# A change to a kernel

A Trainium2 kernel in raw Bass for eight cores. Each change is traced through the code before it is run; then its result is given, and at the end why.

## The inputs

From the reference program:

~~~python
D_MODEL = 1024
BATCH = 4
SEQ = 8192
DEPTH = 1
CHUNK = 64
D_MIX = D_MODEL
D_MLSTM = D_MIX // 2
N_MLSTM_HEADS = 4
DH_MLSTM = D_MLSTM // N_MLSTM_HEADS
CONV_W = 4
D_GMLP = D_MIX - D_MLSTM
N_GMLP_GROUPS = 8
DG_GMLP = D_GMLP // N_GMLP_GROUPS
GMLP_BLOCK = 128
D_IN = 4 * D_MLSTM + 2 * N_MLSTM_HEADS + 2 * D_GMLP
N_EXPERT_GROUPS = 4
EXPERTS_PER_GROUP = 8
N_EXPERTS = N_EXPERT_GROUPS * EXPERTS_PER_GROUP
TOP_K = 2
D_FF_EXPERT = 512
MOE_BLOCK = 128
EPS = 1e-6
def setup_inputs(seed: int = 0) -> dict:
    key = jax.random.key(seed)
    ks = jax.random.split(key, 20)
    f32 = jnp.float32
    nrm = lambda k, shape, scale: jax.random.normal(k, shape, f32) * scale
    return {
        "x": nrm(ks[0], (BATCH, SEQ, D_MODEL), 1.0),
        "norm1_g": 1.0 + nrm(ks[1], (DEPTH, D_MODEL), 0.02),
        "w_in": nrm(ks[2], (DEPTH, D_MODEL, D_IN), D_MODEL ** -0.5),
        "conv_qk": nrm(ks[3], (DEPTH, CONV_W, 2 * D_MLSTM), CONV_W ** -0.5),
        "b_igate": nrm(ks[4], (DEPTH, N_MLSTM_HEADS), 0.1),
        "b_fgate": jnp.linspace(3.0, 6.0, N_MLSTM_HEADS, dtype=f32)[None, :] + nrm(ks[5], (DEPTH, N_MLSTM_HEADS), 0.1),
        "g_mlstm_out": 1.0 + nrm(ks[6], (DEPTH, D_MLSTM), 0.02),
        "g_gmlp_v": 1.0 + nrm(ks[7], (DEPTH, D_GMLP), 0.02),
        "w_spatial": nrm(ks[8], (DEPTH, N_GMLP_GROUPS, GMLP_BLOCK, GMLP_BLOCK), 0.5 * GMLP_BLOCK ** -0.5),
        "b_spatial": 1.0 + nrm(ks[9], (DEPTH, N_GMLP_GROUPS, GMLP_BLOCK), 0.01),
        "g_gmlp_out": 1.0 + nrm(ks[10], (DEPTH, D_GMLP), 0.02),
        "w_out": nrm(ks[11], (DEPTH, D_MIX, D_MODEL), D_MIX ** -0.5),
        "norm2_g": 1.0 + nrm(ks[12], (DEPTH, D_MODEL), 0.02),
        "w_router_group": nrm(ks[13], (DEPTH, D_MODEL, N_EXPERT_GROUPS), D_MODEL ** -0.5),
        "b_router_group": nrm(ks[14], (DEPTH, N_EXPERT_GROUPS), 0.01),
        "w_router_expert": nrm(ks[15], (DEPTH, D_MODEL, N_EXPERTS), D_MODEL ** -0.5),
        "b_router_expert": nrm(ks[16], (DEPTH, N_EXPERTS), 0.01),
        "w_gate": nrm(ks[17], (DEPTH, N_EXPERTS, D_MODEL, D_FF_EXPERT), D_MODEL ** -0.5),
        "w_up": nrm(ks[18], (DEPTH, N_EXPERTS, D_MODEL, D_FF_EXPERT), D_MODEL ** -0.5),
        "w_down": nrm(ks[19], (DEPTH, N_EXPERTS, D_FF_EXPERT, D_MODEL), D_FF_EXPERT ** -0.5),
        "final_g": 1.0 + nrm(jax.random.fold_in(key, 99), (D_MODEL,), 0.02),
    }
~~~

## The kernel

This version passes the check below. Parts that the changes do not touch are left out, as marked.

~~~python
import contextlib
import numpy as np
import concourse.bass as bass
import concourse.mybir as mybir
from concourse.bass_utils import run_bass_kernel_spmd
F32 = mybir.dt.float32
BF16 = mybir.dt.bfloat16
I32 = mybir.dt.int32
AF = mybir.ActivationFunctionType
ALU = mybir.AluOpType
AX = mybir.AxisListType
D = 1024
EPS = 1e-6
NE = 32
NPRE = 8
NST = 8
NSUP = NPRE + NST
# ... lines 18 to 27 left out
C32 Csb G_pe H_pe L_pe M_pe N_pe O_pe S_pe U_pe Up_pe V_pe Y_pe bsp c_eps c_out c_rs c_sq c_y cnt_pe conv den eps fg g1 g_exp g_pe gate
gb_pe gocol gt gu gv h1 h1_st0 h1_st1 h1_st2 hT_pe h_rs h_sq halo hid hidT idsT_pe kcast kt_pe ktm ld_const ld_fg ld_g1 ld_h0 ld_h1 ld_hp
ld_hx ld_ids ld_r0 ld_r1 ld_r2 ld_s0 ld_s1 ld_d0 ld_d1 ld_d2 ld_d3 ld_w0 ld_w1 ld_w2 ld_w3 ld_wsp ld_x0 ld_x1 ld_x2 ld_xs0 ld_xs1 ld_xs2 ld_xs3 ld_xs4 ld_xs5 ld_y0
ld_y1 ld_y2 ld_y3 ld_y4 ld_y5 ld_y6 ld_y7 lg m_e nqa og out_st0 out_st1 out_st2 out_st3 plan plan_row plan_w plan_x q_halo q_pe q_tap qh_pe
qk r_ex r_pe route scat setup_b setup_dve setup_pool sg smask spl sq ssy u_pe v_pe v_rs v_sq ve vn w wcast wconv0 wconv1 wconv2 wconv3
woffT_pe wspT wspT_pe wsp_mask x2 x2T x2T_pe x2_st0 x2_st1 xT xT_pe x_rs x_sq xn xsT xsT_pe y yT yT_pe y_a y_b y_rs y_st0 y_st1 y_st2 y_st3
zero_st zeroed
""".split()
GATE = ["gsb", "a_tm", "cum", "tot", "amax"] + ["mst"] * 12 + ["rwd0", "rhs_g", "rhs_d", "gb", "e0", "dn0"]
# ... lines 37 to 41 left out
def gate_step(h, name):
    return NGATE * h + GATE.index(name) + 1
def route_step(g, name):
    return NROUTE * (g - NPRE) + ROUTE.index(name) + 1
def build():
# ... lines 47 to 50 left out
    x_pre = din("x_pre", [NPRE * 512, D])
# ... lines 52 to 73 left out
    with contextlib.ExitStack() as st:
# ... lines 75 to 92 left out
        br_b = sa([128, 36], F32, "br_b")
# ... lines 94 to 103 left out
        wspT = sa([128, 8, 128], BF16, "wspT")
        wr_f = sa([128, 8, 36], F32, "wr_f")
        wr_b = sa([128, 8, 36], BF16, "wr_b")
# ... lines 107 to 110 left out
        bsp_k = sa([128, 128], BF16, "bsp_k")
        ind_k = sa([128, 512], BF16, "ind_k")
# ... lines 113 to 155 left out
        vn = sa([128, 512], BF16, "vn")
# ... lines 157 to 163 left out
        xn2T = sa([128, 8, 128], BF16, "xn2T")
        lg4 = [sa([128, 4, 36], F32, f"lg4_{i}") for i in range(2)]
# ... lines 166 to 192 left out
        pf = [st.enter_context(nc.psum_tensor(f"pf{i}", [128, 512], F32)) for i in range(6)]
        Bx, By = ptr
        Bq, Bs, Bo, Bu, Bv = pf[0:2], pf[2], pf[3], pf[4], pf[5]
        NTP = 4 * NPRE
        NTA = 4 * NSUP
        def is_main(t):
            return NTP <= t < NTA
        def chans(h):
            return [4, 5, 6, 7, 0, 1, 2, 3] if h >= NPRE else [4, 5, 6, 7]
        def first_chunk(h):
            return 4 * h if h < NPRE else NTP + 8 * (h - NPRE)
        def chunks_of(T):
            h, j = (T + 1) // 4 + 1, (T + 1) % 4
            if h >= NSUP:
                return []
            per = len(chans(h)) // 4
            return [(first_chunk(h) + per * j + i, chans(h)[per * j + i]) for i in range(per)]
        def chunks_through(T):
            h, j = (T + 1) // 4 + 1, (T + 1) % 4
            if h >= NSUP:
                return first_chunk(NSUP)
            return first_chunk(h) + len(chans(h)) // 4 * (j + 1)
        def sums_bank(h):
            return Bu if h == 0 else Bq[0] if h > NPRE else Bq[1]
        def key_bank(T):
# ... lines 218 to 223 stand in the diff
            return s[f"ld_x{t % NXB}"], 16 * (t // NXB + 1)
        def ld_r(m):
            return s[f"ld_r{m % 3}"], 16 * (m // 3 + 1)
        def piece(i):
            kc, part = i % 8, i // 8
            rows = slice(kc * 128, (kc + 1) * 128)
            if part == 0:
                return w_in.ap()[rows, 0:512], wqk[:, kc, 0:512], g1col[:, kc:kc + 1], 512
            if part == 1:
                return w_in.ap()[rows, 1536:2048], wvo[:, kc, 512:1024], g1col[:, kc:kc + 1], 512
            if part == 2:
                return w_in.ap()[rows, 2056:3080], wuv[:, kc, :], g1col[:, kc:kc + 1], 1024
            return w_out.ap()[rows, :], wout[:, kc, :], gocol[:, kc:kc + 1], 1024
# ... lines 237 to 239 left out
        def sync_a(e):
# ... lines 241 to 249 left out
            for kc in range(8):
                e.wait_ge(s["kcast"], max(0, kc - 1))
                e.dma_start(out=stage[kc % 2][:], in_=w_in.ap()[kc * 128:(kc + 1) * 128, 512:1536]).then_inc(s[f"ld_s{kc % 2}"], 16)
                if kc == 1:
                    load_x(2)
                if kc == 3:
# ... lines 256 to 259 left out
                if kc == 5:
# ... lines 261 to 265 left out
            row_bc(br_b, b_r, 36)
# ... lines 267 to 281 left out
            for T in range(NTA + 2):
                if T + 12 < NTA:
# ... lines 284 to 286 left out
                if is_main(T):
# ... lines 288 to 295 left out
        def pool_a(e):
# ... lines 297 to 299 left out
            e.memset(ind_k[:], 0.0).then_inc(s["setup_pool"], 1)
# ... lines 301 to 305 left out
            for q in range(3):
                if q:
                    e.wait_ge(s["setup_pool"], 8 + q)
                e.affine_select(out=ind_k[:].rearrange("p (g c) -> p g c", g=8), in_=ind_k[:].rearrange("p (g c) -> p g c", g=8), pattern=[[-1, 8], [0, 64]],
# ... lines 310 to 320 left out
            def rsqrt(out, ss, n, eps):
                nonlocal n_eps
                e.tensor_scalar(out=ss, in0=ss, scalar1=eps, scalar2=None, op0=ALU.add).then_inc(s["eps"], 1)
# ... lines 324 to 334 left out
            def scatter_ids(m):
                e.wait_ge(s["route"], route_step(NPRE + m // 4, "dst"))
# ... lines 337 to 343 left out
            for T in range(NTA + 2):
                m = T - NTP
                if is_main(T):
                    e.wait_ge(s["v_sq"], m + 1)
                    e.wait_ge(s["vn"], m)
                    rsqrt(rsv[:], ssv[:], 1, EPS * 512).then_inc(s["v_rs"], 1)
                if T < NTA:
                    convert(n)
                    n += 1
                if T + 11 < NTA:
                    x_rs(T + 11)
                if is_main(T):
                    convert(n)
                    n += 1
                if is_main(T - 1):
                    e.wait_ge(s["ssy"], 3 * m)
                    e.wait_ge(s["y"], max(0, 2 * m - 4))
                    e.tensor_scalar(out=ssy[:, 4:12], in0=ssy[:, 4:12], scalar1=EPS * 64, scalar2=None, op0=ALU.add).then_inc(s["eps"], 1)
# ... lines 362 to 364 left out
                if is_main(T):
                    convert(n)
                    n += 1
                if is_main(T - 2):
# ... lines 369 to 378 left out
        def tensor_a(e):
            def x_transposed(t):
                e.wait_ge(s["xn"], t + 1)
                e.wait_ge(s["xT"], t)
                if is_main(t - 10):
                    e.wait_ge(s["ktm"], t - 9)
                for c in range(8):
                    ins = e.transpose(out=Bx[:, c * 128:(c + 1) * 128], in_=xn[t % 2][:, c * 128:(c + 1) * 128], identity=ident_b[:])
                ins.then_inc(s["xT_pe"], 1)
            def project(T, k, ch):
                h = (T + 1) // 4 + 1
                m = T - NTP
                e.wait_ge(s["xT"], 4 * h + 4)
                e.wait_ge(s["q_tap"], max(0, k - 1))
                if 0 < T < NTP and T % 4 == 2:
                    e.wait_ge(s["gate"], gate_step((T + 2) // 4, "amax"))
                if m > 0 and k % 2 == 0:
                    e.wait_ge(s["w"], 2 * m - 1)
                    e.wait_ge(s["nqa"], 2 * m - 1)
                if m > 0 and k % 2 == 1:
                    e.wait_ge(s["gt"], m)
                for kc in range(8):
                    ins = e.matmul(out=Bq[k % 2][:], lhsT=wqk[:, kc, ch * 128:(ch + 1) * 128], rhs=xT[h % 3][:, kc, :], start=(kc == 0), stop=(kc == 7))
                ins.then_inc(s["q_pe"], 1)
            def small_read(T):
                g, j = T // 4, T % 4
                if j == 1 and g + 1 < NSUP:
                    e.wait_ge(s["gate"], gate_step(g + 1, "tot"))
                if j == 2 and g + 1 < NSUP:
                    e.wait_ge(s["gate"], gate_step(g + 1, "gb"))
                if j == 3 and g + 2 < NSUP:
                    e.wait_ge(s["gate"], gate_step(g + 2, "gsb"))
            def gates(h):
                e.wait_ge(s["xT"], 4 * h + 4)
                e.wait_ge(s["gate"], NGATE * h)
                e.wait_ge(s["og"], max(0, 4 * h - 4 - NTP))
                for j in range(4):
                    for kc in range(8):
                        ins = e.matmul(out=Bo[:, j * 8:(j + 1) * 8], lhsT=xT[h % 3][:, kc, j * 128:(j + 1) * 128], rhs=wif[:, kc, :], start=(kc == 0), stop=(kc == 7))
                ins.then_inc(s["g_pe"], 1)
            def gate_sums(T, h):
                rows = sums_bank(h)
                e.wait_ge(s["spl"], 2 * h + 2)
# ... lines 422 to 428 stand in the diff
                    e.matmul(out=rows[0:4, c * 128:(c + 1) * 128], lhsT=gsb[:, c, 0:4], rhs=ident_f[:], start=True, stop=False)
                    ins = e.matmul(out=rows[0:4, c * 128:(c + 1) * 128], lhsT=spl[:, c, :], rhs=triu_f[:], start=False, stop=True)
                ins.then_inc(s["r_pe"], 1)
            def gate_spread(h):
                e.wait_ge(s["gate"], gate_step(h, "rhs_d"))
                e.wait_ge(s["og"], max(0, 4 * h - 1 - NTP))
                e.matmul(out=Bo[:, 64:96], lhsT=ones_f[0:4, :], rhs=rhs8[:].rearrange("p c g -> p (c g)"), start=True, stop=True).then_inc(s["gb_pe"], 1)
            def q_halo():
                for i in range(4):
                    for kc in range(8):
                        ins = e.matmul(out=Bo[:, 96 + 3 * i:99 + 3 * i], lhsT=wqk[:, kc, i * 128:(i + 1) * 128], rhs=xT[(NPRE - 1) % 3][:, kc, 509:512], start=(kc == 0), stop=(kc == 7))
                ins.then_inc(s["qh_pe"], 1)
            def logits(t):
                m = t - NTP
                e.wait_ge(s["x2T"], m + 1)
# ... lines 444 to 450 stand in the diff
                e.wait_ge(s["q_tap"], chunks_of(4 * g + 10)[0][0] + 1 if chunks_of(4 * g + 10) else first_chunk(NSUP))
                e.wait_ge(s["nqa"], min(2 * NT, 2 * (4 * g + 9 - NTP) + 2))
                for j in range(4):
                    for i in range(j):
                        e.matmul(out=Bq[0][:, 128 + 32 * j:160 + 32 * j], lhsT=ones_b[:], rhs=ind_b[:, i, :], start=(i == 0), stop=False)
                    e.matmul(out=Bq[0][:, 128 + 32 * j:160 + 32 * j], lhsT=lstr_b[:], rhs=ind_b[:, j, :], start=(j == 0), stop=True)
                for i in range(4):
                    ins = e.matmul(out=Bq[0][:, 256:288], lhsT=ones_b[:], rhs=ind_b[:, i, :], start=(i == 0), stop=(i == 3))
                ins.then_inc(s["cnt_pe"], 1)
            def values(T):
                x, cols = xcols(T)
                m = T - NTP
                e.wait_ge(s["xT"], T + 1)
# ... lines 464 to 469 stand in the diff
            def keys(T):
                _, cols = xcols(T)
                h = T // 4
                e.wait_ge(s["qk"], first_chunk(h) + 4)
                e.wait_ge(s["ktm"], T)
                if is_main(T):
                    e.wait_ge(s["xT"], min(NTA, T + 10))
                for c in range(4):
                    ins = e.transpose(out=key_bank(T)[:, c * 128:(c + 1) * 128], in_=qkT[h % 2][:, 4 + c, cols], identity=ident_b[:])
                ins.then_inc(s["kt_pe"], 1)
            def gmlp_v(T):
# ... lines 481 to 486 left out
                for kc in range(8):
                    ins = e.matmul(out=Bv[:], lhsT=x[:, kc, cols], rhs=wuv[:, kc, 512:1024], start=(kc == 0), stop=(kc == 7))
                ins.then_inc(s["v_pe"], 1)
            def gmlp_u(T):
# ... lines 491 to 493 left out
                for kc in range(8):
                    ins = e.matmul(out=Bu[:], lhsT=x[:, kc, cols], rhs=wuv[:, kc, 0:512], start=(kc == 0), stop=(kc == 7))
                ins.then_inc(s["u_pe"], 1)
            def out_gate(T):
# ... lines 498 to 503 left out
                for kc in range(8):
                    ins = e.matmul(out=Bo[:], lhsT=x[:, kc, cols], rhs=wvo[:, kc, 512:1024], start=(kc == 0), stop=(kc == 7))
                ins.then_inc(s["O_pe"], 1)
            def scores(T):
# ... lines 508 to 511 left out
                for c in range(4):
                    ins = e.matmul(out=Bs[:, c * 128:(c + 1) * 128], lhsT=q[:, 4 + c, cols], rhs=q[:, c, cols], start=True, stop=True)
# ... lines 514 to 522 left out
            def numer(T):
# ... lines 524 to 528 left out
                e.wait_ge(s["q_tap"], chunks_through(T))
                if T % 4 == 1 and T // 4 + 1 < NSUP:
                    e.wait_ge(s["gate"], gate_step(T // 4 + 1, "amax"))
                if T % 4 == 2 and T // 4 - 2 >= NPRE:
                    e.wait_ge(s["route"], route_step(T // 4 - 2, "base"))
                for hp, bank in ((0, Bq[0]), (1, Bo)):
# ... lines 535 to 551 left out
                m = t - NTP
                e.wait_ge(s["x2"], m + 1)
                e.wait_ge(s["yT"], min(NT, m + 2))
                for c in range(8):
                    ins = e.transpose(out=By[:, c * 128:(c + 1) * 128], in_=xn2t[m % 2][:, c * 128:(c + 1) * 128], identity=ident_b[:])
                ins.then_inc(s["x2T_pe"], 1)
            def update(T):
                e.wait_ge(s["ktm"], T + 1)
                e.wait_ge(s["ve"], 2 * T + 2)
                e.wait_ge(s["C32"], 4 * T)
# ... lines 562 to 568 stand in the diff
                    for hh in range(2):
                        c = 2 * hp + hh
                        ins = e.matmul(out=banks[hp][:, hh * 129:(hh + 1) * 129], lhsT=ktm[:, c, :], rhs=ve[:, c, :], start=True, stop=True)
                    ins.then_inc(s["U_pe"], 1)
            def mix(T):
                m = T - NTP
# ... lines 575 to 582 stand in the diff
            for t in range(9):
                x_transposed(t)
            e.wait_ge(s["kcast"], 9)
            e.wait_ge(s["setup_pool"], SETUP_POOL)
            gates(0)
            first = [(k, 4 + k) for k in range(4)]
            project(-4, *first[0])
            gate_sums(0, 0)
            project(-4, *first[1])
            gate_spread(0)
            gates(1)
            project(-4, *first[2])
            project(-4, *first[3])
            project(-1, *chunks_of(-1)[0])
            e.wait_ge(s["wsp_mask"], 1)
            for half in range(2):
                e.wait_ge(s["gate"], gate_step(0, "amax"))
                for c in range(4):
                    ins = e.transpose(out=(Bu, Bv)[half][:, c * 128:(c + 1) * 128], in_=wsp_f[:, half * 4 + c, :], identity=ident_f[:])
                ins.then_inc(s["wspT_pe"], 1)
            e.wait_ge(s["wspT"], 2)
            e.wait_ge(s["setup_dve"], SETUP_DVE)
            e.wait_ge(s["bsp"], 7)
            def small(T):
                g, j = T // 4, T % 4
                if T == NTP - 5:
                    e.wait_ge(s["wcast"], 8)
# ... lines 610 to 617 stand in the diff
                    gate_spread(g + 1)
                if j == 3 and g + 2 < NSUP:
                    gates(g + 2)
                if j == 2 and g - 2 >= NPRE:
                    count(g - 2)
# ... lines 623 to 636 stand in the diff
                    x_transposed(T + 9)
# ... lines 638 to 643 stand in the diff
                    gmlp_u(T)
                if is_main(T - 2):
                    y_transposed(T - 2)
                if is_main(T - 1):
                    mix(T - 1)
                if T < NTA:
                    values(T)
                if now:
                    project(T, *now[0])
                if T < NTA:
                    keys(T)
                    out_gate(T)
                if is_main(T - 2):
                    project_out(T - 2, 0)
                if T < NTA:
                    scores(T)
                if is_main(T - 3):
# ... lines 661 to 666 stand in the diff
            count(NSUP - 1)
        def scalar_a(e):
            def x_sq(t):
                e.wait_ge(*ld_x(t))
                e.wait_ge(s["x_rs"], max(0, t - 3))
                e.wait_ge(s["x_sq"], t)
                e.activation(out=junk[:], in_=xb[t % NXB][:], func=AF.Square, accum_out=ssx[:, t % 4:t % 4 + 1]).then_inc(s["x_sq"], 1)
            def xT_copy(t):
                x, cols = xcols(t)
                e.wait_ge(s["xT_pe"], t + 1)
                e.copy(out=x[:, :, cols], in_=Bx[:].rearrange("p (c t) -> p c t", c=8)).then_inc(s["xT"], 1)
            def taps(k, ch):
                e.wait_ge(s["q_pe"], k + 1)
                e.wait_ge(s["conv"], 3 * max(0, k - 1))
                e.wait_ge(s["halo"], max(0, 2 * k - 2))
                e.copy(out=pre[k % 2][:, 3:515], in_=Bq[k % 2][:])
                e.wait_ge(s["qk"], max(0, k - 1))
                e.mul(cacc[k % 2][:], Bq[k % 2][:], cw[:, 3, ch:ch + 1]).then_inc(s["q_tap"], 1)
# ... lines 685 to 688 left out
            def softplus(h):
                e.wait_ge(s["gate"], gate_step(h, "gsb"))
# ... lines 691 to 694 left out
            def gate_exps(h):
                p = h % 2
                e.wait_ge(s["gate"], gate_step(h, "dn0"))
                e.wait_ge(s["C32"], max(0, 16 * (h - 1)))
                e.wait_ge(s["ve"], max(0, 8 * (h - 1)))
                e.wait_ge(s["den"], max(0, 8 * (h - 1 - NPRE)))
# ... lines 701 to 707 left out
            def episode(g):
# ... lines 709 to 713 left out
                if g - 1 >= NPRE:
                    route_exps(g - 1)
                e.preload_act_table_set("gelu_apprx_tanh_and_others")
            def gelu_v(T):
                m = T - NTP
                e.wait_ge(s["v_pe"], m + 1)
                e.wait_ge(s["vn"], m)
# ... lines 721 to 756 left out
            def x2_copy(t):
# ... lines 758 to 760 left out
                e.copy(out=xn2T[:].rearrange("p c t -> p (c t)"), in_=By[:]).then_inc(s["x2T"], 1)
# ... lines 762 to 775 left out
            def cast(i):
                _, dst, col, n = piece(i)
                e.wait_ge(s[f"ld_s{i % 2}"], 16 * (4 + i // 2 + 1))
                if i >= 24:
                    e.wait_ge(s["gocol"], 2)
                e.mul(dst, stage[i % 2][:, 0:n], col).then_inc(s["wcast"], 1)
# ... lines 782 to 785 left out
            for kc in range(8):
                e.wait_ge(s[f"ld_s{kc % 2}"], 16 * (kc // 2 + 1))
                e.mul(wqk[:, kc, 512:1024], stage[kc % 2][:, 0:512], g1col[:, kc:kc + 1])
                e.mul(wvo[:, kc, 0:512], stage[kc % 2][:, 512:1024], g1col[:, kc:kc + 1]).then_inc(s["kcast"], 1)
            e.wait_ge(s["ld_const"], 16 * NCONST)
            for kc in range(8):
                ins = e.mul(wif[:, kc, :], wif_f[:, kc, :], g1col[:, kc:kc + 1])
# ... lines 793 to 800 left out
            taps(0, 4)
            taps(1, 5)
            softplus(1)
            gate_exps(0)
            e.preload_act_table_set("gelu_apprx_tanh_and_others")
            silu_tanh(0)
            silu_tanh(1)
            taps(2, 6)
            taps(3, 7)
            silu_tanh(2)
            silu_tanh(3)
            taps(*chunks_of(-1)[0])
            for T in range(NTP):
# ... lines 814 to 826 stand in the diff
                now = chunks_of(T)
                last = chunks_of(T - 1)
                if T + 9 < NTA:
                    xT_copy(T + 9)
                if T < NTA:
                    gelu_v(T)
                if last:
                    silu_tanh(last[-1][0])
                if T < NTA:
                    state_copy(T)
                if is_main(T - 1):
                    w_sq(T - 1)
                if is_main(T - 2):
                    y_copy(T - 2)
                if T + 11 < NTA:
                    x_sq(T + 11)
                if T < NTA:
                    gelu_u(T)
                if is_main(T - 1):
                    gt_sq(T - 1)
                if now:
                    taps(*now[0])
                if T < NTA:
                    keys_copy(T)
                    out_gate(T)
                if now:
                    silu_tanh(now[0][0])
                if is_main(T - 3):
                    x2_copy(T - 3)
                if is_main(T - 2):
                    h_sq(T - 2)
                if now:
                    taps(*now[1])
# ... lines 860 to 867 left out
        def vector_a(e):
# ... lines 869 to 873 left out
            def gate_in(h):
# ... lines 875 to 877 left out
                e.wait_ge(s["gate"], NGATE * h)
                e.tensor_tensor(out=gsb[:], in0=Bo[:, 0:32].rearrange("p (c g) -> p c g", c=4), in1=bif_b[:].unsqueeze(1).broadcast_to([128, 4, 8]), op=ALU.add).then_inc(s["gate"], 1)
            def gate_scan(h):
                e.wait_ge(s["r_pe"], h + 1)
                e.wait_ge(s["gb_pe"], h)
                e.wait_ge(s["gate"], gate_step(h, "gsb"))
                e.tensor_tensor(out=a_tm[:], in0=gsb[:, :, 0:4], in1=Bo[:, 32:48].rearrange("p (c h) -> p c h", c=4), op=ALU.add).then_inc(s["gate"], 1)
                e.tensor_copy(out=cum_sb[:], in_=Bo[:, 32:48].rearrange("p (c h) -> p c h", c=4)).then_inc(s["gate"], 1)
                e.tensor_copy(out=rw[:, 4:8], in_=Bo[0:4, 48:52]).then_inc(s["gate"], 1)
                e.tensor_reduce(out=rw[:, 0:4], in_=sums_bank(h)[0:4, :].rearrange("p (c l) -> p c l", c=4), axis=AX.X, op=ALU.max).then_inc(s["gate"], 1)
                n = gate_step(h, "amax")
                for c in range(4):
                    e.wait_ge(s["gate"], n)
                    e.tensor_copy(out=rw[:, 12 + c:13 + c], in_=m_st[:]).then_inc(s["gate"], 1)
                    e.tensor_tensor(out=rw[:, 8 + c:9 + c], in0=m_st[:], in1=rw[:, c:c + 1], op=ALU.max).then_inc(s["gate"], 1)
                    e.wait_ge(s["gate"], n + 2)
                    e.tensor_tensor(out=m_st[:], in0=rw[:, 8 + c:9 + c], in1=rw[:, 4 + c:5 + c], op=ALU.subtract).then_inc(s["gate"], 1)
                    n += 3
                e.wait_ge(s["gate"], n)
                e.tensor_tensor(out=rw[:, 16:20], in0=rw[:, 12:16], in1=rw[:, 8:12], op=ALU.subtract).then_inc(s["gate"], 1)
                e.tensor_tensor(out=rhs8[:, :, 0:4], in0=ident_f[0:4, 0:4].unsqueeze(1).broadcast_to([4, 4, 4]), in1=rw[:, 8:12].unsqueeze(2).broadcast_to([4, 4, 4]), op=ALU.mult).then_inc(s["gate"], 1)
                e.wait_ge(s["gate"], gate_step(h, "rwd0"))
                e.tensor_tensor(out=rhs8[:, :, 4:8], in0=ident_f[0:4, 0:4].unsqueeze(1).broadcast_to([4, 4, 4]), in1=rw[:, 16:20].unsqueeze(2).broadcast_to([4, 4, 4]), op=ALU.mult).then_inc(s["gate"], 1)
            def gate_out(h):
                e.wait_ge(s["gb_pe"], h + 1)
                e.wait_ge(s["g_exp"], 3 * h)
                e.tensor_copy(out=gb_sb[:], in_=Bo[:, 64:96].rearrange("p (c g) -> p c g", c=4)).then_inc(s["gate"], 1)
                e.wait_ge(s["gate"], gate_step(h, "gb"))
                e.tensor_tensor(out=e0_tm[:], in0=a_tm[:], in1=gb_sb[:, :, 0:4], op=ALU.subtract).then_inc(s["gate"], 1)
                e.tensor_tensor(out=dn0_tm[:], in0=cum_sb[:], in1=gb_sb[:, :, 0:4], op=ALU.subtract).then_inc(s["gate"], 1)
            def values(T):
# ... lines 909 to 913 left out
                e.tensor_tensor(out=ve[:, :, 0:128], in0=Bs[:].rearrange("p (h d) -> p h d", h=4), in1=e_tm[g % 2][:, j, :].unsqueeze(2).broadcast_to([128, 4, 128]), op=ALU.mult).then_inc(s["ve"], 1)
                e.tensor_copy(out=ve[:, :, 128:129], in_=e_tm[g % 2][:, j, :].unsqueeze(2)).then_inc(s["ve"], 1)
            def conv(k, ch):
# ... lines 917 to 920 left out
                e.wait_ge(s["q_tap"], k + 1)
                e.wait_ge(s["halo"], 2 * k + 1)
                e.tensor_copy(out=halo[:, ch, :], in_=p[:, 512:515]).then_inc(s["halo"], 1)
                for t in range(3):
                    e.wait_ge(s["conv"], 3 * k + t)
                    e.scalar_tensor_tensor(out=ca[:], in0=p[:, t:t + 512], scalar=cw[:, t, ch:ch + 1], in1=ca[:], op0=ALU.mult, op1=ALU.add).then_inc(s["conv"], 1)
            def silu_mul(k, ch, h):
# ... lines 928 to 933 left out
                e.scalar_tensor_tensor(out=qkT[h % 2][:, ch, :], in0=sg[k % 2][:], scalar=1.0, in1=cacc[k % 2][:], op0=ALU.add, op1=ALU.mult).then_inc(s["qk"], 1)
            def mask(T):
# ... lines 936 to 938 left out
                e.tensor_tensor(out=smask[:], in0=Bs[:].rearrange("p (h l) -> p h l", h=4), in1=triu_f[:].unsqueeze(1).broadcast_to([128, 4, 128]), op=ALU.mult).then_inc(s["smask"], 1)
            def v_norm(T):
# ... lines 941 to 944 left out
                e.scalar_tensor_tensor(out=vn[:], in0=gv[:], scalar=rsv[:, 0:1], in1=ggv_b[:], op0=ALU.mult, op1=ALU.mult).then_inc(s["vn"], 1)
            def weigh(T):
# ... lines 947 to 949 left out
                for hp, bank in ((0, Bq[0]), (1, Bo)):
                    e.wait_ge(s["N_pe"], 2 * m + hp + 1)
                    e.scalar_tensor_tensor(out=wt[m % 2][:, 2 * hp:2 * hp + 2, :], in0=og[:, 256 * hp:256 * hp + 256].rearrange("p (h d) -> p h d", h=2), scalar=1.0,
                                           in1=bank[:, 0:258].rearrange("p (h d) -> p h d", h=2)[:, :, 0:128], op0=ALU.add, op1=ALU.mult).then_inc(s["w"], 1)
            def denominators(T):
                g, j, m = T // 4, T % 4, T - NTP
                e.wait_ge(s["den"], 2 * m)
                for hp, bank in ((0, Bq[0]), (1, Bo)):
# ... lines 958 to 965 left out
            def w_sum(T):
# ... lines 967 to 969 left out
                e.tensor_reduce(out=ssy[:, 0:4], in_=sq[:, 0:512].rearrange("p (h d) -> p h d", h=4), axis=AX.X, op=ALU.add).then_inc(s["ssy"], 1)
                e.wait_ge(s["ssy"], 3 * m + 1)
                e.wait_ge(s["den"], 2 * m + 2)
                e.scalar_tensor_tensor(out=ssy[:, 0:4], in0=den[:], scalar=512 * EPS, in1=ssy[:, 0:4], op0=ALU.mult, op1=ALU.add).then_inc(s["ssy"], 1)
            def gt_sum(T):
                m = T - NTP
                e.wait_ge(s["sq"], 2 * m + 2)
                e.tensor_reduce(out=ssy[:, 4:12], in_=sq[:, 512:1024].rearrange("p (g c) -> p g c", g=8), axis=AX.X, op=ALU.add).then_inc(s["ssy"], 1)
            def state(T):
                g, j, m = T // 4, T % 4, T - NTP
                banks = update_banks(T)
                e.wait_ge(s["C32"], 4 * T)
                e.wait_ge(s["g_exp"], 3 * g + 2)
                if is_main(T):
                    e.wait_ge(s["Csb"], 4 * m + 4)
                for hp in range(2):
                    e.wait_ge(s["U_pe"], 2 * T + hp + 1)
                    for hh in range(2):
                        c = 2 * hp + hh
                        e.scalar_tensor_tensor(out=C32[:, c, :], in0=C32[:, c, :], scalar=dec[g % 2][:, j, c:c + 1], in1=banks[hp][:, hh * 129:(hh + 1) * 129], op0=ALU.mult, op1=ALU.add).then_inc(s["C32"], 1)
            def gated(T):
# ... lines 991 to 994 left out
                e.tensor_tensor(out=gt[m % 2][:].rearrange("p g c -> p (g c)"), in0=Bq[1][:], in1=gu[:], op=ALU.mult).then_inc(s["gt"], 1)
# ... lines 996 to 1003 left out
            def residual(t, half):
# ... lines 1005 to 1008 left out
                e.tensor_tensor(out=hs, in0=(Bv, Bu)[half][:], in1=hs, op=ALU.add).then_inc(s["h1"], 1)
            def x2_norm(t):
                m = t - NTP
                e.wait_ge(s["h_rs"], m + 1)
                e.wait_ge(s["h1"], 2 * m + 2)
                e.wait_ge(s[f"x2_st{m % 2}"], 16 * (m // 2))
                e.wait_ge(s["x2T_pe"], max(0, m - 1))
                e.scalar_tensor_tensor(out=xn2t[m % 2][:], in0=h1b[m % 3][:], scalar=rsh[:, 0:1], in1=g2_b[:], op0=ALU.mult, op1=ALU.mult).then_inc(s["x2"], 1)
            def logits(t):
                m = t - NTP
# ... lines 1019 to 1025 stand in the diff
                e.wait_ge(s["lg"], 4 * (g - NPRE) + 4)
                e.wait_ge(s["route"], route_step(g, "r_max") - 1)
                e.wait_ge(s["r_ex"], 2 * (g - NPRE))
                e.tensor_reduce(out=rmax[:], in_=lg[:, :, 0:4], axis=AX.X, op=ALU.max).then_inc(s["route"], 1)
                at("r_max")
                e.tensor_tensor(out=req[:], in0=lg[:, :, 0:4], in1=rmax[:].unsqueeze(2).broadcast_to([128, 4, 4]), op=ALU.is_equal).then_inc(s["route"], 1)
                e.tensor_tensor(out=rdg[:], in0=lg[:, :, 0:4], in1=rmax[:].unsqueeze(2).broadcast_to([128, 4, 4]), op=ALU.subtract).then_inc(s["route"], 1)
                at("r_eq")
                e.tensor_tensor(out=rmsk[:], in0=lg[:, :, 4:36].rearrange("p t (g j) -> p t g j", g=4), in1=req[:].unsqueeze(3).broadcast_to([128, 4, 4, 8]), op=ALU.mult).then_inc(s["route"], 1)
                at("r_msk")
                e.tensor_reduce(out=le8[:], in_=rmsk[:].rearrange("p t g j -> p t j g"), axis=AX.X, op=ALU.add).then_inc(s["route"], 1)
# ... lines 1037 to 1041 left out
                e.scalar_tensor_tensor(out=le8[:], in0=re1[:], scalar=-1e30, in1=le8[:], op0=ALU.mult, op1=ALU.add).then_inc(s["route"], 1)
# ... lines 1043 to 1047 left out
            def route_weights(g):
                m = 4 * (g - NPRE)
                at = lambda name: e.wait_ge(s["route"], route_step(g, name))
                at("r_e2")
                e.wait_ge(s["cnt_pe"], g - NPRE)
# ... lines 1053 to 1055 left out
                e.tensor_tensor(out=ind_b[:], in0=E1[:], in1=E2[:], op=ALU.add).then_inc(s["route"], 1)
                e.wait_ge(s["r_ex"], 2 * (g - NPRE) + 2)
                e.tensor_reduce(out=rz[:], in_=rex[:, :, 0:4], axis=AX.X, op=ALU.add).then_inc(s["route"], 1)
                e.tensor_scalar(out=rp[:, :, 0], in0=rex[:, :, 4], scalar1=1.0, scalar2=None, op0=ALU.add).then_inc(s["route"], 1)
# ... lines 1060 to 1065 left out
            def route_places(g):
                m = 4 * (g - NPRE)
                at = lambda name: e.wait_ge(s["route"], route_step(g, name))
                e.wait_ge(s["cnt_pe"], g - NPRE + 1)
                at("r_w2")
                e.tensor_tensor(out=posf[:], in0=Bq[0][:, 128:256].rearrange("p (t x) -> p t x", t=4), in1=base_b[:].unsqueeze(1).broadcast_to([128, 4, 32]), op=ALU.add).then_inc(s["route"], 1)
                at("pos")
                e.tensor_tensor(out=base_b[:], in0=Bq[0][:, 256:288], in1=base_b[:], op=ALU.add).then_inc(s["route"], 1)
# ... lines 1074 to 1076 left out
                e.tensor_reduce(out=dstf[:, 0, m:m + 4], in_=t32[:], axis=AX.X, op=ALU.add).then_inc(s["route"], 1)
                at("t_b")
                e.tensor_reduce(out=dstf[:, 1, m:m + 4], in_=posf[:], axis=AX.X, op=ALU.add).then_inc(s["route"], 1)
# ... lines 1080 to 1091 left out
            e.tensor_copy(out=wr_b[:], in_=wr_f[:]).then_inc(s["setup_dve"], 1)
# ... lines 1093 to 1097 left out
            for out, in0, in1 in ((bsp_k[:], bsp_f[:], None), (bsp_d[:], bsp_f[:], bsp_k[:]), (bsp_t[:], bsp_d[:], None), (bsp_d[:], bsp_d[:], bsp_t[:]),
                                  (bsp_k[32:40, :], bsp_t[32:40, :], None), (bsp_t[:], bsp_d[:], None), (bsp_k[64:72, :], bsp_t[64:72, :], None)):
# ... lines 1100 to 1118 left out
            conv(3, 7)
            silu_mul(2, 6, 0)
            silu_mul(3, 7, 0)
            for half in range(2):
                e.wait_ge(s["wspT_pe"], half + 1)
                e.tensor_copy(out=wspT[:, half * 4:(half + 1) * 4, :].rearrange("p a b -> p (a b)"), in_=(Bu, Bv)[half][:]).then_inc(s["wspT"], 1)
            e.wait_ge(s["gocol"], 4)
            def small(T):
                g, j = T // 4, T % 4
                if T == NTP - 5:
# ... lines 1129 to 1136 stand in the diff
                    if g - 2 >= NPRE:
                        route_weights(g - 2)
                if j == 2:
                    if 1 <= g + 1 < NSUP:
                        gate_out(g + 1)
                    if g - 2 >= NPRE:
                        route_places(g - 2)
                if j == 3:
                    if g + 2 < NSUP:
                        gate_in(g + 2)
                    if NPRE <= g - 1 < NSUP - 1:
                        route_top(g - 1)
            for T in range(NTP):
# ... lines 1150 to 1157 stand in the diff
                if len(now) > 1:
                    conv(*now[0])
                    silu_mul(*now[0], (T + 1) // 4 + 1)
                small(T)
            for T in range(NTP, NTA + 3):
                now = chunks_of(T)
# ... lines 1164 to 1171 stand in the diff
                if last:
                    silu_mul(*last[-1], T // 4 + 1)
                if is_main(T - 1):
                    w_sum(T - 1)
                    gated(T - 1)
                if T < NTA:
                    v_norm(T)
                if is_main(T - 3):
                    x2_norm(T - 3)
                if T < NTA:
                    values(T)
                if is_main(T - 1):
                    gt_sum(T - 1)
                if T + 10 < NTA:
                    x_norm(T + 10)
                if now:
                    conv(*now[0])
                if is_main(T - 1):
                    y_out(T - 1)
                if is_main(T - 2):
                    residual(T - 2, 0)
                if T < NTA:
                    mask(T)
                if now:
# ... lines 1196 to 1201 stand in the diff
            route_places(NSUP - 1)
        with nc.Block() as block:
            block.sync(sync_a)
            block.gpsimd(pool_a)
            block.tensor(tensor_a)
            block.scalar(scalar_a)
            block.vector(vector_a)
        stA.close()
        stB = contextlib.ExitStack()
        def sbb(shape, dt, name):
# ... lines 1212 to 1283 left out
        def pool_b(e):
# ... lines 1285 to 1340 left out
            for ti in range(NT):
                f = fs[:, ti % 2:ti % 2 + 1]
                e.wait_ge(s["c_sq"], ti + 1)
                e.tensor_scalar(out=f, in0=f, scalar1=EPS * D, scalar2=None, op0=ALU.add).then_inc(s["c_eps"], 1)
# ... lines 1345 to 1351 left out
        def tensor_b(e):
# ... lines 1353 to 1357 left out
            def x_transposed(t):
                e.wait_ge(*ld_xs(t))
                e.wait_ge(s["xsT"], t)
                for kc in range(8):
                    ins = e.transpose(out=ptr[0][:, kc * 128:(kc + 1) * 128], in_=xs[t % NXS][:, kc * 128:(kc + 1) * 128], identity=ident_b[:])
                ins.then_inc(s["xsT_pe"], 1)
            def gate(t):
# ... lines 1365 to 1370 left out
                for kc in range(8):
                    ins = e.matmul(out=pf[w][:], lhsT=xsT[w][:, kc, :], rhs=wb[:, kc * 1024:kc * 1024 + 512], start=(kc == 0), stop=(kc == 7))
                ins.then_inc(s["G_pe"], 1)
            def up(t):
# ... lines 1375 to 1377 left out
                for kc in range(8):
                    ins = e.matmul(out=pf[2 + w][:], lhsT=xsT[w][:, kc, :], rhs=wb[:, kc * 1024 + 512:(kc + 1) * 1024], start=(kc == 0), stop=(kc == 7))
# ... lines 1380 to 1398 left out
            gate(0)
            up(0)
            for t in range(NBLK):
                if t + 1 < NBLK:
                    gate(t + 1)
# ... lines 1404 to 1438 left out
        def vector_b(e):
# ... lines 1440 to 1450 left out
            step(e.tensor_scalar(out=cnt, in0=cnt, scalar1=1.0 / 128, scalar2=63.5 / 128, op0=ALU.mult, op1=ALU.add))
            step(e.tensor_copy(out=pl_i[:], in_=cnt))
            step(e.tensor_copy(out=nbf, in_=pl_i[:]))
            step(e.tensor_tensor_scan(out=end, data0=nbf, data1=nbf, initial=0.0, op0=ALU.add, op1=ALU.bypass))
# ... lines 1455 to 1458 left out
            step(e.tensor_reduce(out=e_b, in_=le_e, axis=AX.X, op=ALU.add))
            step(e.scalar_tensor_tensor(out=le_b, in0=beg, scalar=p128[:, 0:1], in1=le_e, op0=ALU.is_le, op1=ALU.subtract))
            step(e.tensor_tensor(out=le_b, in0=le_b, in1=val, op=ALU.mult))
            step(e.tensor_reduce(out=rel, in_=le_b, axis=AX.X, op=ALU.add))
            step(e.tensor_scalar(out=none, in0=e_b, scalar1=float(NE), scalar2=BIGI, op0=ALU.is_equal, op1=ALU.mult))
            step(e.scalar_tensor_tensor(out=rel, in0=rel, scalar=p128[:, 0:1], in1=none, op0=ALU.add, op1=ALU.add))
# ... lines 1465 to 1467 left out
            step(e.tensor_scalar(out=le_p, in0=end, scalar1=1.0, scalar2=p128[:, 0:1], op0=ALU.add, op1=ALU.is_le))
            step(e.tensor_reduce(out=e_p, in_=le_p, axis=AX.X, op=ALU.add))
            step(e.scalar_tensor_tensor(out=new, in0=e_p, scalar=e_b, in1=head, op0=ALU.not_equal, op1=ALU.max))
            step(e.tensor_scalar(out=new, in0=new, scalar1=-BIGI, scalar2=BIGI, op0=ALU.mult, op1=ALU.add))
            step(e.tensor_scalar(out=woff, in0=e_b, scalar1=float(NE - 1), scalar2=128.0, op0=ALU.min, op1=ALU.mult))
            step(e.tensor_tensor(out=woff, in0=woff, in1=new, op=ALU.add))
            step(e.tensor_scalar(out=wof[:], in0=lane[:], scalar1=woff, scalar2=None, op0=ALU.add))
# ... lines 1475 to 1481 left out
            step(e.tensor_tensor(out=xf[:, 2, :], in0=xf[:, 0, :], in1=v, op=ALU.add))
            step(e.tensor_tensor(out=xf[:, 2, :], in0=xf[:, 2, :], in1=xf[:, 1, :], op=ALU.add))
# ... lines 1484 to 1504 left out
            def weigh(ti):
# ... lines 1506 to 1508 left out
                e.scalar_tensor_tensor(out=h, in0=yc[ti % NYC][0][:], scalar=pw[:, ti, 2:3], in1=h, op0=ALU.mult, op1=ALU.add).then_inc(s["c_y"], 1)
                e.wait_ge(s["c_y"], 2 * ti + 1)
                e.scalar_tensor_tensor(out=h, in0=yc[ti % NYC][1][:], scalar=pw[:, ti, 3:4], in1=h, op0=ALU.mult, op1=ALU.add).then_inc(s["c_y"], 1)
# ... lines 1512 to 1565 left out
~~~

## The check

Each version is built for the chip and then run in the instruction-level simulator with its race detector on. The run must end, and the outputs must be finite and agree with the reference within bounds. A version can fail by a data race, a semaphore race, a deadlock, NaN or inf, wrong values, a read of memory that it has not written, or a refusal by the build. The simulator fills memory that was never written with NaN and refuses most reads of bytes that still belong to an earlier tile.

## Change 1, to the kernel above

~~~diff
--- before.py
+++ after.py
@@ -218,6 +218,8 @@
             return Bx if is_main(T) else By
         def update_banks(T):
             return (Bs, Bq[1]) if T >= NTP - 1 else (Bu, Bv)
+        def logits_of(T):
+            return [T - 4] if is_main(T - 4) and T <= NTA else [], [T - 3] if NTA <= T < NTA + 3 else []
         def xcols(t):
             return xT[(t // 4) % 3], slice((t % 4) * 128, (t % 4 + 1) * 128)
         def ld_x(t):
@@ -422,7 +424,7 @@
                 e.wait_ge(s["gate"], gate_step(h, "gsb"))
                 e.wait_ge(s["og"], max(0, T - NTP + 1))
                 if h:
-                    e.wait_ge(s["q_tap"], chunks_of(T)[0][0] + 1 if is_main(T) and chunks_of(T) else chunks_through(T))
+                    e.wait_ge(s["q_tap"], chunks_of(T)[0][0] + 1 if is_main(T) and chunks_of(T) else chunks_through(T) - (h < NPRE))
                 for c in range(4):
                     e.matmul(out=Bo[:, 32 + c * 4:36 + c * 4], lhsT=triu_f[:], rhs=spl[:, c, :], start=True, stop=True)
                     e.matmul(out=Bo[0:4, 48 + c:49 + c], lhsT=spl[:, c, :], rhs=ones_f[:, 0:1], start=True, stop=True)
@@ -444,7 +446,7 @@
                 e.wait_ge(s["lg"], m)
                 e.wait_ge(s["smask"], min(NT, m + 4))
                 for kc in range(8):
-                    ins = e.matmul(out=Bs[:, 448:484], lhsT=xn2T[:, kc, :], rhs=wr_b[:, kc, :], start=(kc == 0), stop=(kc == 7))
+                    ins = e.matmul(out=Bs[:, 258:294], lhsT=xn2T[:, kc, :], rhs=wr_b[:, kc, :], start=(kc == 0), stop=(kc == 7))
                 ins.then_inc(s["L_pe"], 1)
             def count(g):
                 e.wait_ge(s["route"], route_step(g, "ind"))
@@ -464,6 +466,7 @@
                 e.wait_ge(s["ve"], 2 * T)
                 if m >= 0:
                     e.wait_ge(s["C32"], 4 * T - 2)
+                    e.wait_ge(s["lg"], max(0, m - 3))
                 for kc in range(8):
                     ins = e.matmul(out=Bs[:], lhsT=x[:, kc, cols], rhs=wvo[:, kc, 0:512], start=(kc == 0), stop=(kc == 7))
                 ins.then_inc(s["V_pe"], 1)
@@ -562,7 +565,6 @@
                 banks = update_banks(T)
                 if T >= NTP - 1:
                     e.wait_ge(s["smask"], T - NTP + 1)
-                    e.wait_ge(s["lg"], max(0, T - NTP - 2))
                 for hp in range(2):
                     if hp and T >= NTP - 1:
                         e.wait_ge(s["q_tap"], chunks_through(T))
@@ -575,8 +577,8 @@
                 e.wait_ge(s["vn"], m + 1)
                 e.wait_ge(s["C32"], min(4 * NTA - 4, 4 * T + 4))
                 e.wait_ge(s["q_tap"], chunks_through(T))
+                e.matmul(out=Bq[1][:], lhsT=bsp_k[:], rhs=ind_k[:], start=True, stop=False)
                 for c in range(8):
-                    e.matmul(out=Bq[1][:, c * 64:(c + 1) * 64], lhsT=bsp_k[:], rhs=ind_k[:, c * 64:(c + 1) * 64], start=True, stop=False)
                     ins = e.matmul(out=Bq[1][:, c * 64:(c + 1) * 64], lhsT=wspT[:, c, :], rhs=vn[:, c * 64:(c + 1) * 64], start=False, stop=True)
                 ins.then_inc(s["M_pe"], 1)
             e.wait_ge(s["setup_dve"], 1)
@@ -610,8 +612,6 @@
                     e.wait_ge(s["gate"], NGATE * NPRE)
                     q_halo()
                     e.wait_ge(s["q_halo"], 1)
-                if is_main(T - 3):
-                    logits(T - 3)
                 if j == 1 and 1 <= g + 1 < NSUP:
                     gate_sums(T, g + 1)
                 if j == 2 and 1 <= g + 1 < NSUP:
@@ -623,14 +623,14 @@
             for T in range(NTP):
                 now = chunks_of(T)
                 x_transposed(T + 9)
+                project(T, *now[0])
                 values(T)
                 if T:
                     update(T - 1)
-                project(T, *now[0])
                 keys(T)
+                small(T)
                 if len(now) > 1:
                     project(T, *now[1])
-                small(T)
             for T in range(NTP, NTA + 3):
                 now = chunks_of(T)
                 if T + 9 < NTA:
@@ -638,6 +638,8 @@
                 if T < NTA:
                     gmlp_v(T)
                     update(T - 1)
+                for t in logits_of(T)[0]:
+                    logits(t)
                 if is_main(T - 1):
                     numer(T - 1)
                 if T < NTA:
@@ -661,6 +663,8 @@
                     x2_transposed(T - 3)
                 if is_main(T - 2):
                     project_out(T - 2, 1)
+                for t in logits_of(T)[1]:
+                    logits(t)
                 small(T)
                 if now:
                     project(T, *now[1])
@@ -814,13 +818,13 @@
                 now = chunks_of(T)
                 xT_copy(T + 9)
                 x_sq(T + 11)
+                taps(*now[0])
                 silu_tanh(chunks_of(T - 1)[-1][0])
-                taps(*now[0])
                 keys_copy(T)
+                cast(T)
                 if len(now) > 1:
                     silu_tanh(now[0][0])
                     taps(*now[1])
-                cast(T)
                 if T % 4 == 3:
                     episode(T // 4)
             for T in range(NTP, NTA + 3):
@@ -1019,7 +1023,7 @@
                 g = t // 4
                 e.wait_ge(s["L_pe"], m + 1)
                 e.wait_ge(s["route"], max(0, NROUTE * (g - 2 - NPRE) + ROUTE.index("r_msk") + 1))
-                e.tensor_tensor(out=lg4[g % 2][:, t % 4, :], in0=Bs[:, 448:484], in1=br_b[:], op=ALU.add).then_inc(s["lg"], 1)
+                e.tensor_tensor(out=lg4[g % 2][:, t % 4, :], in0=Bs[:, 258:294], in1=br_b[:], op=ALU.add).then_inc(s["lg"], 1)
             def route_top(g):
                 lg = lg4[g % 2]
                 at = lambda name: e.wait_ge(s["route"], route_step(g, name))
@@ -1129,8 +1133,6 @@
                     e.wait_ge(s["qh_pe"], 1)
                     e.tensor_copy(out=halo[:, 0:4, :], in_=Bo[:, 96:108].rearrange("p (c t) -> p c t", c=4)).then_inc(s["q_halo"], 1)
                     e.wait_ge(s["q_halo"], 1)
-                if is_main(T - 3):
-                    logits(T - 3)
                 if j == 1:
                     if 1 <= g + 1 < NSUP:
                         gate_scan(g + 1)
@@ -1150,8 +1152,8 @@
                 now = chunks_of(T)
                 last = chunks_of(T - 1)
                 conv(*last[-1])
-                if T:
-                    state(T - 1)
+                if T > 1:
+                    state(T - 2)
                 x_norm(T + 10)
                 silu_mul(*last[-1], T // 4 + 1)
                 values(T)
@@ -1164,8 +1166,12 @@
                 last = chunks_of(T - 1)
                 if last:
                     conv(*last[-1])
+                if T == NTP:
+                    state(T - 2)
                 if T < NTA:
                     state(T - 1)
+                for t in logits_of(T)[0]:
+                    logits(t)
                 if is_main(T - 1):
                     weigh(T - 1)
                     denominators(T - 1)
@@ -1196,6 +1202,8 @@
                     silu_mul(*now[0], (T + 1) // 4 + 1)
                 if is_main(T - 2):
                     residual(T - 2, 1)
+                for t in logits_of(T)[1]:
+                    logits(t)
                 small(T)
             route_top(NSUP - 1)
             route_weights(NSUP - 1)
~~~

### Trace

1. The diff in order.
 - `logits_of(T)`: a new helper giving token indices only.
 - `gate_sums`: the `q_tap` count outside the main branch becomes `chunks_through(T) - (h < NPRE)`. It guards `sums_bank(h)`.
 - PE `logits`: output moves from Bs 448:484 to Bs 258:294.
 - PE `values`: adds a wait on `lg`, max(0, m-3).
 - `update`: loses its wait on `lg`.
 - `mix`: eight `bsp_k` matmuls become one over all of Bq[1].
 - PE `small`: loses `logits(T - 3)`.
 - PE first loop: `project(T, *now[0])` goes before `values`, and `small(T)` goes before `project(T, *now[1])`.
 - PE main loop: `logits(T - 4)` comes after `update(T - 1)`; at the tail `logits(T - 3)` comes before `small`.
 - ACT first loop: `taps(*now[0])` before `silu_tanh`, `cast(T)` earlier.
 - DVE `logits` reads Bs 258:294 and leaves `small`.
 - DVE first loop: `state(T - 2)` in place of `state(T - 1)`, with a catch-up at T == NTP. The main loop places `logits` as PE does.

2. `logits_of`, NTP = 32, NTA = 64. T = 32..35 give nothing. T = 36 gives t = 32, and T = 64 gives t = 60 in the first list and t = 61 in the second. T = 65 and 66 give 62 and 63. Each of 32..63 appears once and in order, identically on PE and DVE. Coverage is sound.

3. `mix`. Are all accumulated columns seeded? `bsp_k` is [128,128] and `ind_k` [128,512], so one matmul covers 512 fp32, exactly one bank, with start=True. The eight `start=False` matmuls then find their bits set and add. The Trainium skill's PSUM page says a write without the first flag adds where the bit is set. No later start occurs in this group, and the shape is legal.

4. DVE `state` lag. At trip T, PE `update(T-1)` waits for `C32` >= 4(T-1), which needs `state(T-2)`. T = 2: `update(1)` needs 4, and DVE runs `state(0)` in trip 2 after `conv`. `state(0)` needs `U_pe` 2, from PE trip 1. T = 31: `state(29)`. T = 32: `state(30)`, then `state(31)`. `update(31)` uses (Bs, Bq[1]) and waits for `C32` 124 = `state(30)`, issued before `state(31)`. No state is lost and no cycle appears here.

5. PE first-loop order, head. `project(T, *now[0])` at T = 2 waits for gate step (1, "amax"), which comes from `gate_scan(1)` in DVE trip 1, fed by PE `small(1)`. That is an earlier trip on both sides. The `q_tap` need is k-1, met by taps of the chunk before last. It closes.

6. `gate_sums` early. T = 1, h = 1: bank Bq[1]. `chunks_of(1)`: h' = 1, j = 2, one per trip, chunk 4+2 = 6. `chunks_through(1)` = 4+3 = 7, minus 1 gives 6. Is the occupant of Bq[1] gone? Chunk 5 is the odd one and its tap brings `q_tap` to 6; chunk 6 is in Bq[0]. It is safe. T = 25, h = 7: h' = 7, chunk 28+2 = 30, again even; the wait is 31-1 = 30, covering chunk 29. Safe too.

7. `gate_sums` at the last prefix trip with j == 1: T = 29, g = 7, h = 8. Is the chunk waited for already issued by PE?
 - `is_main(29)` is False, so the wait takes the else arm: `chunks_through(T) - (h < NPRE)`.
 - `h < NPRE` is 8 < 8, False, so nothing is subtracted.
 - `chunks_through(29)`: h' = 30//4 + 1 = 8, j = 2. `first_chunk(8)` = 32, `chans(8)` has 8 entries, so two per trip: 32 + 2*3 = 38.
 - `chunks_of(29)` = chunks 36 and 37.
 The wait is therefore `q_tap` >= 38.

8. Who brings `q_tap` to 38? Each `taps` increments once, in chunk order: the prologue does 0 to 4, T = 0..26 do 5 to 31, and from T = 27 (h' = 8) two per trip: T = 27 does 32, 33; T = 28 does 34, 35; T = 29 does 36, 37. The 38th increment is `taps(37)`, which begins with `e.wait_ge(s["q_pe"], k + 1)` = 38. `q_pe` reaches 38 only through `project(29, 37, ...)`. In the new loop PE issues `keys(T)`, then `small(T)`, then `if len(now) > 1: project(T, *now[1])`. Thus PE sits in `small(29)` on `q_tap` >= 38 while the instruction that must precede the increment is behind it on the same queue. Before the change `project(T, *now[1])` stood ahead of `small(T)`.

9. Can anything avoid that path? `small(29)` has j == 1 and 1 <= 8 < 16, so `gate_sums(29, 8)` is called; `if h:` is true for 8. No other printed line increments `q_tap`. ACT gets to `taps(37)` and blocks at `q_pe` 37; DVE goes on to block on work that PE has not done. No timing changes this.

10. ACT reorder. `taps(*now[0])` before the previous `silu_tanh` needs `qk` k-1, `conv` 3(k-1) and `halo` 2k-2. For k = 5 at T = 0, `qk` 4 needs chunks 0..3, finished in the DVE prologue, and `conv` 12 covers chunks 0..3 as well. `silu_tanh` of chunk 4 is not needed by it. For k = 33 as second chunk, `silu_tanh(now[0][0])` still precedes. No cycle shows. The left-out part of `silu_tanh` is not needed for the finding.

11. Main-loop Bs. `values(T)` at T = 36 waits for `lg` 1, so `logits(32)` has been read before the bank is overwritten, and `update(T)` follows `values(T)`, so the removed wait is implied. Does anything hold PE `logits(T-4)` off DVE `state(T-1)`? Its waits are `x2T` m+1, `lg` m and `smask` m+4 = T-NTP, i.e. `mask(T-1)`, which DVE issues before `state(T-1)`. After `update(T-1)` PE may write Bs 258:294 while DVE reads Bs 0:258: disjoint bytes, same bank and quadrants. The PSUM page says such a pair collides. This is a possible bank conflict, from T = 36 on.

12. Ranking. The bank conflict needs trip 36. The wait of step 7 stops PE in trip 29 on every schedule, so trip 36 is never entered. The forecast is a deadlock among PE and ACT: PE waits for `q_tap` 38, ACT for `q_pe` 38.

Verdict before the run: it deadlocks (chance of passing: 2 in 100).

### Result

The version deadlocked.

~~~text
DeadlockException: Deadlock detected!
simulate(): machine quiescent with 5 timeline(s) still parked — deadlock:
  Core 0: ACT waits for PE, PE waits for ACT.
  Core 0: ACT is stuck at I-10644 (EventSemaphore, just before kernel.py:686): q_pe (Sem199) is 37 and must be >= 38. PE I-3688 (Matmult, kernel.py:403) would add 1, but comes 26 instructions after I-3662, where PE is stuck; 58 more instructions would add to it.
  Core 0: PE is stuck at I-3662 (EventSemaphore, just before kernel.py:429): q_tap (Sem200) is 37 and must be >= 38. ACT I-10649 (Activation, kernel.py:688) would add 1, but comes 5 instructions after I-10644, where ACT is stuck; 58 more instructions would add to it.
  Core 0: DVE is stuck at I-14394 (EventSemaphore, just before kernel.py:888): r_pe (Sem204) is 8 and must be >= 9. PE I-3678 (Matmult, kernel.py:432) would add 1, but comes 16 instructions after I-3662, where PE is stuck; 7 more instructions would add to it.
  Core 0: PL is stuck at I-703 (EventSemaphore, just before kernel.py:325): x_sq (Sem239) is 41 and must be >= 42. ACT I-10655 (Activation, kernel.py:677) would add 1, but comes 11 instructions after I-10644, where ACT is stuck; 22 more instructions would add to it.
  Core 0: SP is stuck at I-264 (EventSemaphore, just before kernel.py:248): xn (Sem240) is 40 and must be >= 41. DVE I-14449 (TensorScalarPtr, kernel.py:877) would add 1, but comes 55 instructions after I-14394, where DVE is stuck; 23 more instructions would add to it.
~~~

## Trying a fix

Steps 7 and 8 found it: PE I-3662 is `gate_sums`' wait, `q_tap` 37 of 38, and ACT I-10644 is `taps`' wait, `q_pe` 37 of 38. A repair keeping the order can wait only for chunk 35, then hold chunk 37 out of `Bq[1]` until "amax" of h = 8.

~~~diff
--- before.py
+++ after.py
@@ -393,6 +393,6 @@
                 e.wait_ge(s["xT"], 4 * h + 4)
                 e.wait_ge(s["q_tap"], max(0, k - 1))
-                if 0 < T < NTP and T % 4 == 2:
-                    e.wait_ge(s["gate"], gate_step((T + 2) // 4, "amax"))
+                if 0 < T < NTP and (T % 4 == 2 or (T == NTP - 3 and k % 2 == 1)):
+                    e.wait_ge(s["gate"], gate_step((T + 3) // 4, "amax"))
                 if m > 0 and k % 2 == 0:
                     e.wait_ge(s["w"], 2 * m - 1)
@@ -425,5 +425,5 @@
                 e.wait_ge(s["og"], max(0, T - NTP + 1))
                 if h:
-                    e.wait_ge(s["q_tap"], chunks_of(T)[0][0] + 1 if is_main(T) and chunks_of(T) else chunks_through(T) - (h < NPRE))
+                    e.wait_ge(s["q_tap"], chunks_of(T)[0][0] + 1 if is_main(T) and chunks_of(T) else chunks_through(T) - len(chunks_of(T)))
                 for c in range(4):
                     e.matmul(out=Bo[:, 32 + c * 4:36 + c * 4], lhsT=triu_f[:], rhs=spl[:, c, :], start=True, stop=True)
~~~

At T = 29 the count is 38 - 2 = 36, supplied in trip 28; h below 8 still subtracts 1, and h = 16 subtracts 0. The new "amax" wait closes the overwrite of the sums in `Bq[1]`; DVE was already parked in `gate_scan(8)` for `r_pe` alone, so it should not deadlock. The remaining risk is the main loop, never reached before: step 11's sharing of Bs and the left-out waits around the late `state(30)`. Chance of passing: 77 in 100.

The patched version stopped with an error in the simulator.

~~~text
RuntimeError: I-3990: start=False matmul into pf1 outside an open accumulation group in that PSUM bank (none started, already stopped, or the data belongs to another group): missing start=True?
~~~

### A second try, on top of the first

The deadlock is gone; a fault that it hid now shows. The message names `pf1`, which is `Bq[1]`, and a start=False matmul with no open group in that bank. In the main loop `mix` fits: one `bsp_k` matmul now opens one group over 512 columns, but the spatial matmul for c = 0 has stop=True and closes it, so c = 1 arrives outside any group. Step 3 looked only at the written bits. Replacing eight `bsp_k` matmuls by one set this off; the single group must stop at c = 7 alone, which keeps the merge. Step 11 is mended too: the moved `logits(T - 4)` writes Bs 258:294 while `state(T - 1)` may read Bs 0:258, so PE waits for `C32` 4(T - 1) + 2 = 4t + 14, capped at 252.

~~~diff
--- before.py
+++ after.py
@@ -446,4 +446,5 @@
                 e.wait_ge(s["lg"], m)
                 e.wait_ge(s["smask"], min(NT, m + 4))
+                e.wait_ge(s["C32"], min(4 * NTA - 4, 4 * t + 14))
                 for kc in range(8):
                     ins = e.matmul(out=Bs[:, 258:294], lhsT=xn2T[:, kc, :], rhs=wr_b[:, kc, :], start=(kc == 0), stop=(kc == 7))
@@ -580,5 +581,5 @@
                 e.matmul(out=Bq[1][:], lhsT=bsp_k[:], rhs=ind_k[:], start=True, stop=False)
                 for c in range(8):
-                    ins = e.matmul(out=Bq[1][:, c * 64:(c + 1) * 64], lhsT=wspT[:, c, :], rhs=vn[:, c * 64:(c + 1) * 64], start=False, stop=True)
+                    ins = e.matmul(out=Bq[1][:, c * 64:(c + 1) * 64], lhsT=wspT[:, c, :], rhs=vn[:, c * 64:(c + 1) * 64], start=False, stop=(c == 7))
                 ins.then_inc(s["M_pe"], 1)
             e.wait_ge(s["setup_dve"], 1)
~~~

The seed and the eight spatial matmuls now form one group, with no other PE write to `Bq[1]` between them. The `C32` wait is met by `state(T - 1)`, which DVE issues before its own `logits`, and `mix(T - 1)` later in the trip already waits for the full count, so a cycle is unlikely. The risks are a group check that follows columns instead of the bank, and later main-loop trips that no run has reached. Chance of passing: 80 in 100.

The patched version passed the check.

The run confirms both tries together, in the simulator; the patched version was not run on a chip. The deadlock is cured and the early `small(T)` kept. Chunk 37 now waits until DVE has read the sums. The first try speaks of h = 16, but `gate_sums` is never called with it, as `small` asks for g + 1 < NSUP. The `stop` hunk satisfies the simulator's group rule and leaves the sums as they were. The `C32` wait in `logits` was not tested alone, so neither its need nor the collision is proven. It gives up the overlap of `logits(T - 4)` with the first half of `state(T - 1)`.

## Why change 1 failed

An engine does not pass a wait whose increment depends on its own later instruction. That rule is in the code and the message. Before the change `project(T, *now[1])` preceded `small(T)`, so the count could be reached and the sums came after the chunk in `Bq[1]`. A chip running these waits would hang too. The Trainium skill's page on hangs names unsatisfiable semaphore waits as a cause.

The second fault has a rule of the simulator: for the matmuls of this kernel, one with start=False needs an open accumulation group in its bank, and stop=True closes the group. The eight pairs that stood in `mix` before the change each opened and closed their own. The Trainium skill's PSUM page says that the last-matmul flag has no observable effect on hardware, so that fault is one of the check and not of the sums on a chip.

The trace in hindsight. The forecast of a deadlock was right, and steps 7 and 8 decided it.

Step 3 finds `mix` sound from the start flags and the written bits alone. It does not ask where the group ends, and the first try's run stopped on that.

One reason in step 11 is false as written. The wait removed from `update(T)` asked for `lg` m-2, while `values(T)` asks only for m-3, so it is not implied. It is no longer needed, because only the logits up to `logits(T - 4)`, m-3 of them, now precede `update(T)` on the PE queue.

Steps 5 and 6 do not ask what chunk 37, now issued after the sums, does to them in `Bq[1]`; the patched version adds a wait for it.

Step 11's collision in Bs was never run: the first two runs stopped before trip 36, and the patched version orders the two accesses by `C32`. Step 10 leaves the hidden part of `silu_tanh` open, and says so.

To carry over. When work on an in-order queue is moved behind a block that holds waits, recompute each wait of that block for every kind of trip, including those after the per-trip count changes, here from one chunk to two, and check both that its increment does not need the moved work and that the moved work does not overwrite the block's result. When several accumulation groups are merged into one, check the stop flags as well as the start flags.
